# A change to a kernel

A Trainium2 kernel in raw Bass. Each change is traced through the code before it is run; then its result is given, and at the end why.

## The inputs

From the reference program:

~~~python
D_MODEL = 1024
BATCH = 1
SEQ = 2048
DEPTH = 1
N_META = 16
EXPAND = 2
D_MIX = EXPAND * D_MODEL
POOL_WINDOWS = (2, 4, 8, 16)
N_POOL_GROUPS = len(POOL_WINDOWS)
D_POOL = D_MIX // 4
POOL_GROUP = D_POOL // N_POOL_GROUPS
MAX_WINDOW = max(POOL_WINDOWS)
D_SSM = D_MIX - D_POOL
SSM_HEAD_DIM = 64
N_SSM_HEADS = D_SSM // SSM_HEAD_DIM
N_SSM_GROUPS = 4
HEADS_PER_GROUP = N_SSM_HEADS // N_SSM_GROUPS
D_STATE = 128
CONV_WIDTH = 4
CHUNK = 128
D_XBC = D_SSM + 2 * N_SSM_GROUPS * D_STATE
D_IN_PROJ = D_POOL + D_SSM + D_XBC + N_SSM_HEADS
META_PAD = (-N_META) % CHUNK
D_FF = 4 * D_MODEL
EPS = 1e-5
kernel_name = "hymba_pool_ssd_hybrid"
_drawn_inputs = setup_inputs
def setup_inputs(seed: int = 0) -> dict:
    key = jax.random.key(seed)
    ks = jax.random.split(key, 20)
    f32 = jnp.float32
    nrm = lambda k, shape, s: jax.random.normal(k, shape, f32) * s
    dt0 = jnp.exp(jax.random.uniform(ks[8], (DEPTH, N_SSM_HEADS), f32, np.log(1e-3), np.log(1e-1)))
    return {
        "x": nrm(ks[0], (BATCH, SEQ, D_MODEL), 1.0),
        "meta": nrm(ks[1], (N_META, D_MODEL), 1.0),
        "norm_mix_w": 1.0 + nrm(ks[2], (DEPTH, D_MODEL), 0.05),
        "w_in": nrm(ks[3], (DEPTH, D_MODEL, D_IN_PROJ), D_MODEL ** -0.5),
        "pool_w": nrm(ks[4], (DEPTH, N_POOL_GROUPS, POOL_GROUP, POOL_GROUP), POOL_GROUP ** -0.5),
        "pool_scale": 1.0 + nrm(ks[5], (DEPTH, D_POOL), 0.1),
        "conv_w": nrm(ks[6], (DEPTH, CONV_WIDTH, D_XBC), CONV_WIDTH ** -0.5),
        "conv_b": nrm(ks[7], (DEPTH, D_XBC), 0.02),
        "dt_bias": dt0 + jnp.log(-jnp.expm1(-dt0)),
        "a_log": jnp.log(jax.random.uniform(ks[9], (DEPTH, N_SSM_HEADS), f32, 1.0, 16.0)),
        "d_skip": 1.0 + nrm(ks[10], (DEPTH, N_SSM_HEADS), 0.1),
        "ssm_norm_w": 1.0 + nrm(ks[11], (DEPTH, D_SSM), 0.05),
        "w_out": nrm(ks[12], (DEPTH, D_MIX, D_MODEL), D_MIX ** -0.5),
        "norm_ffn_w": 1.0 + nrm(ks[13], (DEPTH, D_MODEL), 0.05),
        "w_ff1": nrm(ks[14], (DEPTH, D_MODEL, D_FF), D_MODEL ** -0.5),
        "w_ff2": nrm(ks[15], (DEPTH, D_FF, D_MODEL), D_FF ** -0.5),
        "norm_f_w": 1.0 + nrm(ks[16], (D_MODEL,), 0.05),
    }
def setup_inputs(seed=0):
    import zlib
    import numpy as np
    out = dict(_drawn_inputs(seed))
    spreads = {}
    factors = {'meta': 2.752, 'conv_b': 2.846}
    for name, (base, spread) in spreads.items():
        noise = np.random.default_rng([zlib.crc32(name.encode()), seed]).standard_normal(out[name].shape)
        drawn = base * np.exp(spread * noise) if base else spread * noise
        out[name] = __import__('jax').numpy.asarray(drawn.astype(out[name].dtype))
    for name, factor in factors.items():
        out[name] = (out[name] * factor).astype(out[name].dtype)
    return out
~~~

## The kernel

This version passes the check below. Parts that the changes do not touch are left out, as marked.

~~~python
from contextlib import ExitStack
import concourse.bass as bass
from concourse import mybir
P = 128
D_MODEL, SEQ, N_META = 1024, 2048, 16
D_POOL, D_SSM, HEAD = 512, 1536, 64
GROUPS, HEADS_PER_GROUP = 4, 6
HEADS = GROUPS * HEADS_PER_GROUP
GW = HEADS_PER_GROUP * HEAD
D_FF = 4096
EPS = 1e-5
FAR = -1e30
COL_Z, COL_X = D_POOL, D_POOL + D_SSM
COL_B = COL_X + D_SSM
COL_C = COL_B + GROUPS * P
COL_DT = COL_C + GROUPS * P
TB = 512
BLOCKS = SEQ // TB
CH = TB // P
KT = D_MODEL // P
CONV_TILES = (D_SSM + 2 * GROUPS * P) // P
# ... lines 22 to 26 left out
RING = 4
# ... lines 28 to 54 left out
    def __init__(self, sem, per_block, start=1):
        self.sem, self.per_block, self.start = sem, per_block, start
# ... lines 57 to 59 left out
class Steps:
    def __init__(self, eng, sem):
        self.eng, self.sem, self.n = eng, sem, 0
    def link(self, ins):
        self.n += 1
        ins.then_inc(self.sem, 1)
        self.eng.wait_ge(self.sem, self.n)
# ... lines 67 to 78 left out
def build(nc, x, meta, norm_mix_w, w_in, pool_w, pool_scale, conv_w, conv_b, dt_bias, a_log,
          d_skip, ssm_norm_w, w_out, norm_ffn_w, w_ff1, w_ff2, norm_f_w, out):
    ctx = ExitStack()
    with ctx:
        def sb(name, shape, dt=F32):
            return ctx.enter_context(nc.sbuf_tensor(name, shape, dt))
        def sem(name):
            return ctx.enter_context(nc.semaphore(name))
        signals = []
# ... lines 88 to 91 left out
        ident = sb("ident", [P, P])
# ... lines 93 to 98 left out
        T_hi_at = nc.sbuf_base
        T_hi = sb("T_hi", [P, 16, TB], F32R)
        T_lo_at = nc.sbuf_base
        T_lo = sb("T_lo", [P, 16, TB], F32R)
        raw_at = nc.sbuf_base
        raw = sb("raw", [P, RING, 1024])
# ... lines 105 to 107 left out
        R0 = nc.sbuf_base
        F = sb("F", [P, F_SIZE])
# ... lines 110 to 120 left out
        S = sb("S", [P, GROUPS, GW])
        hist = sb("hist", [P, CONV_TILES, 3])
        phist = sb("phist", [P, 4, 16])
        tri = sb("tri", [P, P])
        ones = sb("ones", [P, P])
        ident_r = sb("ident_r", [P, P], F32R)
        barred = sb("barred", [P, P], F32R)
        pw = sb("pw", [P, 4, P])
# ... lines 129 to 142 left out
        v, nv, ev, s_, q_, dA, acs, alast = [steps_of[:, i * NB:(i + 1) * NB] for i in range(8)]
        dtt = sb("dtt", [P, NB])
        ea = sb("ea", [P, NB])
        cd = sb("cd", [P, NB])
        dte = sb("dte", [P, NB])
        dtw = dte
        ss, rstd, ssf, r2, neg_half, eps = [small[:, (2 + i) * CH:(3 + i) * CH] for i in range(6)]
        ssy, rsy = small[:, 32:33], small[:, 36:37]
        def at(name, shape, offset, dt=F32):
            return nc.alloc_sbuf_tensor_at(name, shape, dt, offset=offset)
# ... lines 153 to 156 left out
        stage = at("stage", [P, 2, 7, TB], R0 + 32768)
# ... lines 158 to 185 left out
        bank = [ctx.enter_context(nc.psum_tensor(f"bank{i}", [P, 512], F32)) for i in range(4)]
# ... lines 187 to 195 left out
        def per_head(t, c, g, rows=P):
# ... lines 197 to 201 left out
        raw_ready = [sem(f"raw_ready{i}") for i in range(RING)]
# ... lines 203 to 205 left out
        w_loaded = [sem(f"w_loaded{i}") for i in range(RING)]
# ... lines 207 to 282 left out
        w2_loaded = [sem(f"w2_loaded{i}") for i in range(5)]
        w2_sum_ready, w2_hi, w2_lo = sem("w2_sum_ready"), sem("w2_hi"), sem("w2_lo")
        t_loaded = [sem(f"t_loaded{i}") for i in range(2)]
# ... lines 286 to 301 stand in the diff
        m_in = F[0:16, 0:1024]
        m_n = F[0:16, 1024:2048]
        m_tok = F[0:16, 0:2048]
        m_hT = F[:, 2048:2176].rearrange("p (k t) -> p k t", t=16)
        TILES = 16
        m_acc = F[:, 2560:2816].rearrange("p (m t) -> p m t", t=16)
# ... lines 308 to 324 stand in the diff
            return nc.vector.scalar_tensor_tensor(nv[0:rows, 0:n], v[0:rows, 0:n], -1.0,
                                                  v[0:rows, 0:n], ALU.mult, ALU.min)
        def softplus_rest(steps, rows, n, chunks, part=None):
            R, N = slice(0, rows), slice(0, n)
            if part in (0, None):
                steps.link(nc.vector.tensor_scalar(q_[R, N], ev[R, N], 2.0, None, ALU.add))
                steps.link(nc.vector.reciprocal(s_[R, N], q_[R, N]))
                steps.link(nc.vector.tensor_tensor(s_[R, N], s_[R, N], ev[R, N], ALU.mult))
                steps.link(nc.vector.tensor_tensor(q_[R, N], s_[R, N], s_[R, N], ALU.mult))
# ... lines 334 to 348 left out
        def put(sp, N, src):
            sp.dma_start(raw[:, N % RING, :].rearrange("p (k c) -> p k c", c=src.shape[2]),
                         src).then_inc(raw_ready[N % RING], 16)
        def in_unit(n):
            c = unit_column(n)
            return win[:, c:c + P].rearrange("(k p) c -> p k c", p=P)
# ... lines 355 to 361 left out
        def weights_ready(pe, N):
            if N < UNITS:
                pe.wait_ge(w_lo_ready, N + 1)
            else:
                pe.wait_ge(w_loaded[(N - UNITS) % RING], 32 * ((N - UNITS) // RING + 1))
        def high_part(act, N):
            if N >= UNITS:
                return
            act.wait_ge(raw_ready[N % RING], 16 * (N // RING + 1))
# ... lines 371 to 373 left out
            nc.scalar.activation(w_hi[:, N % 2, :], raw[:, N % RING, :], ACT.Copy
                                 ).then_inc(w_hi_ready, 1)
        def low_part(pool, N):
# ... lines 377 to 379 left out
            nc.gpsimd.tensor_tensor(w_lo[:, N % 2, :], raw[:, N % RING, :],
                                    w_hi[:, N % 2, :].bitcast(F32), ALU.subtract
                                    ).then_inc(w_lo_ready, 1)
# ... lines 383 to 388 stand in the diff
                        (norm_mix_w.rearrange("a (t c) -> (a t) c", c=P), 0, 100, 108),
                        (norm_ffn_w.rearrange("a (t c) -> (a t) c", c=P), 0, 108, 116),
                        (pool_scale.rearrange("a (t c) -> (a t) c", c=P), 0, 116, 120),
# ... lines 392 to 420 stand in the diff
                pool.memset(ones[:, :], 1.0).then_inc(c_pool, 1)
                pool.memset(eps[:, :], EPS)
                pool.memset(neg_half[:, :], -0.5).then_inc(c_pool, 1)
                pool.wait_ge(c_pool, 3)
                pool.affine_select(out=ident[:, :], in_=ident[:, :], compare_op=ALU.not_equal,
                                   fill=1.0, base=0, pattern=[[-1, P]], channel_multiplier=1
                                   ).then_inc(c_pool, 1)
                pool.affine_select(out=below[:, :], in_=ones[:, :], compare_op=ALU.is_gt,
                                   fill=0.0, base=0, pattern=[[-1, P]], channel_multiplier=1)
                pool.affine_select(out=tri[:, :], in_=ones[:, :], compare_op=ALU.is_ge,
                                   fill=0.0, base=0, pattern=[[1, P]], channel_multiplier=-1
                                   ).then_inc(c_pool, 1)
                pool.wait_ge(c_act, 1)
                pool.tensor_tensor(rstd[0:16, 0:1], ss[0:16, 0:1], eps[0:16, 0:1], ALU.add
                                   ).then_inc(c_pool, 1)
# ... lines 436 to 450 stand in the diff
                                     ).then_inc(c_act, 1)
# ... lines 452 to 459 stand in the diff
                        act.wait_ge(p_sumsq, t)
# ... lines 461 to 483 stand in the diff
            def _(pe):
                pe.wait_ge(c_pool, 5)
                pe.wait_ge(rows_loaded, 16 * 6)
                nc.tensor.transpose(bank[1][:, 0:120], prow[0:120, 0, :], ident[0:120, 0:120])
                nc.tensor.transpose(bank[1][:, 120:132], prow[0:12, 1, :], ident[0:12, 0:12]
                                    ).then_inc(c_pe, 1)
                pe.wait_ge(c_act, 2)
                for k in range(KT):
                    mm = nc.tensor.transpose(bank[2][:, 16 * k:16 * k + 16],
# ... lines 493 to 559 stand in the diff
                nc.vector.memset(seg_s[:, :, :].bitcast(F32), 0.0)
                steps.link(nc.vector.memset(pick, 0.0))
# ... lines 562 to 567 stand in the diff
                steps.link(nc.vector.tensor_copy(pick[32:56, :], ident[32:56, 32:56]))
                nc.vector.tensor_reduce(head_of[:, 0:HEADS_PER_GROUP],
                                        pick.rearrange("p (g r) -> p r g", g=GROUPS),
                                        mybir.AxisListType.X, ALU.add)
                steps.link(nc.vector.tensor_reduce(
                    in_group[:, :], pick.rearrange("p (g r) -> p g r", g=GROUPS),
                    mybir.AxisListType.X, ALU.add))
                nc.vector.tensor_scalar(not_group[:, :], in_group[:, :], -1.0, None, ALU.mult)
                per_row = head_of[:, 0:HEADS_PER_GROUP]
                nc.vector.tensor_copy(
                    seg_l[64:120, :, :, :],
                    per_row.unsqueeze(1).unsqueeze(3).to_broadcast([56, CH, HEADS_PER_GROUP, P])
                    ).then_inc(c_vec, 1)
                dve.wait_ge(c_pe, 1)
                nc.vector.tensor_scalar(par[:, 0:100], bank[1][:, 0:100], 0.5, None, ALU.mult)
                nc.vector.tensor_copy(par[:, 100:132], bank[1][:, 100:132]).then_inc(c_vec, 1)
                dve.wait_ge(c_vec, 3)
                dve.wait_ge(c_pe, 2)
                nc.vector.tensor_tensor(
# ... lines 587 to 599 stand in the diff
                stage(0)
# ... lines 601 to 621 stand in the diff
                    dst = m_acc if k == 0 else m_tmp
# ... lines 623 to 645 stand in the diff
                    ).then_inc(c_vec, 1)
                stage(5)
                for g in range(GROUPS):
                    dve.wait_ge(c_pe, 6 + g)
                    nc.vector.tensor_copy(S[:, g, :], bank[4 + g][:, 0:GW])
# ... lines 651 to 659 stand in the diff
        LAST = BLOCKS - 1
        PROD = 7 * PAIRS
        PRODS = 2 * PROD
# ... lines 663 to 686 left out
        def w2_quarter(c, name):
            r, nh = int(name[0]) - 1, int(name[1]) - 1
            rows = w_ff2[0, c * 1024:(c + 1) * 1024, nh * 512:(nh + 1) * 512]
# ... lines 690 to 743 left out
        with nc.Block() as block:
            @block.sync
            def _(sp):
# ... lines 747 to 821 left out
                def store_pair(p):
                    half, i = divmod(p, PAIRS)
# ... lines 824 to 877 left out
                def t_load(x):
                    if x >= STEPS2:
                        return
                    q, half = divmod(x, 2)
# ... lines 882 to 884 left out
                    for s in range(2):
                        sp.wait_ge(T_stored[s], 16 * (8 * half + 2 * c + 2))
                    sp.dma_start(t_raw[x % 2][:, :, :], T_scr[half, c, i]
                                 ).then_inc(t_loaded[x % 2], 16)
                def acc_load(name, half):
                    th, nh = int(name[0]) - 1, int(name[1]) - 1
                    r, cols = (2 * half + th) * TB, slice(nh * 512, (nh + 1) * 512)
                    sp.dma_start(acc_th[th][:, half * CH:(half + 1) * CH, cols],
                                 h_scr[r:r + TB, cols].rearrange("(t p) d -> p t d", p=P)
                                 ).then_inc(acc_arrived(name, half)[0], 16)
                for p in range(2 * PAIRS):
# ... lines 896 to 899 left out
                    if p == 2:
                        hT_ready.wait(sp, LAST, KT)
# ... lines 902 to 943 left out
                for x in range(1, STEPS2):
                    if x > 1:
                        t_load(x + 2)
                    q, half = divmod(x, 2)
# ... lines 948 to 953 left out
                    if half == 0 and i == 4:
                        w2_load(4 * c + 7)
                    if half == 0 and i == 5:
                        w2_load(4 * c + 6)
                    if half == 0 and i == 6:
                        w2_load(4 * c + 5)
# ... lines 960 to 966 stand in the diff
                                 ).then_inc(out_stored, 16)
                sp.wait_ge(out_stored, 16 * len(final_tiles))
            @block.gpsimd
            def _(pool):
                steps = Steps(pool, pool_sem)
                def inverse_root(b, dst, src, sums, nsum, count, n_out):
                    sums.wait(pool, b, nsum)
                    steps.link(nc.gpsimd.tensor_tensor(src, src, eps[:, 0:n_out], ALU.add))
                    nc.gpsimd.tensor_tensor(dst, src, neg_half[:, 0:n_out], ALU.pow
                                            ).then_inc(count.sem, 1)
                def right_sum(name, s):
                    n = RIGHT_SUMS.index(name)
                    q11, q12, q22, q21 = [quad[:, i, :, :] for i in range(4)]
                    dst, a, o = {"t1": (t1_at, q12, q11), "t2": (q11, q22, t1_at),
# ... lines 981 to 1028 left out
                def left_sum(p, name):
                    a11, a12, a21, a22 = [left_quarter(p, x) for x in ("11", "12", "21", "22")]
                    s1, s2, s34 = w_sum
                    if name == "s1":
# ... lines 1033 to 1035 left out
                        ins = nc.gpsimd.tensor_tensor(s1[:, :, :], a21, a22, ALU.add)
                    if name == "s2":
# ... lines 1038 to 1040 left out
                        ins = nc.gpsimd.tensor_tensor(s2[:, :, :], s1[:, :, :], a11, ALU.subtract)
# ... lines 1042 to 1058 left out
                def left_low(g):
# ... lines 1060 to 1063 left out
                    hi, lo = w1_slot(g)
                    nc.gpsimd.tensor_tensor(lo, left_source(g), hi.bitcast(F32), ALU.subtract
                                            ).then_inc(w1_lo_pool, 1)
                def bg(j, n):
# ... lines 1068 to 1070 left out
                    dst, a, o = ((0, 1, 0), (1, 2, 1), (2, 2, 0), (3, 2, 3))[n]
# ... lines 1072 to 1092 left out
                def second_sum(c, name):
                    q21, q11, q12, q22 = [w2_quarter_at(c, x) for x in W2_QUARTERS]
                    dst, a, o = {"t1": (q11, q12, q11), "t2": (w2_sum, q22, q11),
# ... lines 1096 to 1111 left out
                for q in range(QX):
# ... lines 1113 to 1115 left out
                    hi, lo = w2_slot(q)
# ... lines 1117 to 1131 left out
            def _(act):
# ... lines 1133 to 1184 left out
                def right_high(i):
                    name = RIGHT[FIRST[i]]
                    hi, lo = right_slot(i)
# ... lines 1188 to 1471 left out
            def _(pe):
# ... lines 1473 to 1486 left out
                def down_unit(b, u, kp, w, bank_free):
                    whi, wlo = [x.rearrange("p (k c) -> p k c", c=512) for x in w]
                    for t in range(CH):
                        if u == 0:
                            bank_free(t)
                        for kk in range(2):
                            tok = slice(t * P, (t + 1) * P)
                            hi, lo = T_hi[:, 2 * kp + kk, tok], T_lo[:, 2 * kp + kk, tok]
# ... lines 1495 to 1520 left out
                def slot1(b, q, g, c):
                    cols = slice(c * P, (c + 1) * P)
# ... lines 1523 to 1582 left out
                for b in range(BLOCKS):
                    hn_lo.wait(pe, b, 0)
                    for k in range(KT):
                        nc.tensor.matmul(bank[2][0:2 * HEADS, :], wdt_both[:, k, :],
                                         hnT_hi[:, k, :], start=(k == 0), stop=False,
                                         skip_group_check=True)
                        mm = nc.tensor.matmul(bank[2][0:HEADS, :], wdt_hi[:, k, :],
                                              hnT_lo[:, k, :], start=False, stop=(k == KT - 1),
                                              skip_group_check=True)
# ... lines 1592 to 1679 left out
                def bank_free(p, m):
# ... lines 1681 to 1690 left out
                    elif p == 1:
                        hT_ready.wait(pe, LAST, KT - 1 if m == 5 else KT)
# ... lines 1693 to 1722 left out
                for x in range(STEPS2):
                    q, half = divmod(x, 2)
# ... lines 1725 to 1727 left out
                    for t in range(CH):
# ... lines 1729 to 1737 left out
                        for k in range(4):
                            for j, (a, w) in enumerate(((thi, whi), (thi, wlo), (tlo, whi))):
                                mm = nc.tensor.matmul(bank[4 * half + t][:, :], a[:, k, tok],
# ... lines 1741 to 1743 left out
                                                      stop=(SECOND[q % 7] not in (1, 6, 5)
                                                            and k == 3 and j == 2),
                                                      skip_group_check=True)
# ... lines 1747 to 1753 stand in the diff
                        return
                    s = n % 2
                    up_evac.wait(dve, b, n + 1)
                    for k in (2, 1, 0):
                        w = par[:, W_CONV + 20 * k + ct:W_CONV + 20 * k + ct + 1]
                        ins = nc.vector.scalar_tensor_tensor(
                            acc[:, s, 0:TB], pre[:, s, k:k + TB], w, acc[:, s, 0:TB],
                            ALU.mult, ALU.add)
# ... lines 1762 to 1764 left out
                def finish(b, n):
# ... lines 1766 to 1790 left out
                    for lev in range(i + 1):
                        sh = 1 << lev
                        lo = first + sh
# ... lines 1794 to 1796 left out
                        else:
                            dst = bufs[lev]
# ... lines 1799 to 1804 left out
                def norm_low(b, k):
                    hn_hi.wait(dve, b, k + 1)
                    nc.vector.scalar_tensor_tensor(
                        hnT_lo[:, k, :], bank[2 + k % 2][:, :],
                        par[:, W_NMIX + k:W_NMIX + k + 1], hnT_hi[:, k, :].bitcast(F32),
                        ALU.mult, ALU.subtract).then_inc(hn_lo.sem, 1)
# ... lines 1811 to 1820 left out
                def running_sums(b, k):
                    nc.vector.tensor_tensor(
# ... lines 1823 to 1825 left out
                        head_of[:, 0:HEADS_PER_GROUP].unsqueeze(2).to_broadcast(
                            [56, HEADS_PER_GROUP, P]), ALU.mult).then_inc(seg_l_ready.sem, 1)
# ... lines 1828 to 1833 left out
                def y_low(b, q):
                    g, c = divmod(q, CH)
                    yT_hi.wait(dve, b, q + 1)
                    for i in range(3):
                        w = par[:, W_NSSM + 3 * g + i:W_NSSM + 3 * g + i + 1]
                        cols = slice(c * P, (c + 1) * P)
# ... lines 1840 to 1843 left out
                def right_low(i):
                    hi, lo = right_slot(i)
# ... lines 1846 to 1960 left out
                def left_low(g):
# ... lines 1962 to 1964 left out
                    hi, lo = w1_slot(g)
                    nc.vector.tensor_tensor(lo, left_source(g), hi.bitcast(F32), ALU.subtract
                                            ).then_inc(w1_lo_dve, 1)
                def c_ops(p, i):
# ... lines 1969 to 1981 left out
                    elif m == 6:
                        dve.wait_ge(c_op, 6 * p + 1)
                        ins = nc.vector.tensor_tensor(u2, ps, p1, ALU.add)
                    elif m == 7:
                        ins = nc.vector.tensor_tensor(u3, ps, p1, ALU.add)
                    elif m == 5:
                        dve.wait_ge(c_op, 6 * p + 3)
                        ins = nc.vector.tensor_tensor(c22, ps, u3, ALU.add)
                    elif m == 4:
                        dve.wait_ge(c_op, 6 * p + 4)
                        ins = nc.vector.tensor_tensor(c21, u3, ps, ALU.subtract)
                    else:
                        ins = nc.vector.tensor_tensor(c12, ps, u2, ALU.add)
                    ins.then_inc(c_op, 1)
                def t_sums(p, first, last):
# ... lines 1997 to 2001 left out
                    for n, (dst, a, o, op) in enumerate(((s1, c12, c22, ALU.add),
# ... lines 2003 to 2009 left out
                        nc.vector.tensor_tensor(dst, a, o, op).then_inc(t_sum, 1)
                def refill_low(r, s):
                    i = REFILL_PLAIN.index(r)
                    hi, lo = right_slot(r)
# ... lines 2014 to 2018 left out
                def t_low(x, s):
# ... lines 2020 to 2023 left out
                    hi, lo = t_slot(x)
# ... lines 2025 to 2027 left out
                def accumulate(x, t):
# ... lines 2029 to 2035 left out
                    for n, (name, sign) in enumerate(todo):
                        if q < 4:
                            dve.wait_ge(*acc_arrived(name, x % 2))
                        dst = tile_of(x, t, name)
                        if sign > 0:
                            ins = nc.vector.tensor_tensor(dst, src, dst, ALU.add)
                        else:
                            ins = nc.vector.tensor_tensor(dst, dst, src, ALU.subtract)
                        if n == len(todo) - 1:
                            ins.then_inc(acc_done, 1)
# ... lines 2046 to 2052 stand in the diff
                for g in range(3):
                    left_low(g)
                for g in range(PRODS):
                    p, i = divmod(g, 7)
# ... lines 2057 to 2103 left out
~~~

## The check

Each version is built for the chip and then run in the instruction-level simulator with its race detector on. The run must end, and the outputs must be finite and agree with the reference within bounds. A version can fail by a data race, a semaphore race, a deadlock, NaN or inf, wrong values, a read of memory that it has not written, or a refusal by the build. The simulator fills memory that was never written with NaN and refuses most reads of bytes that still belong to an earlier tile.

## Change 1, to the kernel above

~~~diff
--- before.py
+++ after.py
@@ -286,16 +286,18 @@
         t_hi, t_lo = sem("t_hi"), sem("t_lo")
         prod2, acc_done = sem("prod2"), sem("acc_done")
         acc_loaded = [sem(f"acc_loaded{i}") for i in range(4)]
-        wf_loaded = sem("wf_loaded")
+        plain_loaded = sem("plain_loaded")
         f_sumsq, f_rstd, f_out, out_stored = sem("f_sumsq"), sem("f_rstd"), sem("f_out"), sem("out_stored")
         dve_sem, pool_sem = sem("dve_step"), sem("pool_step")
+        dve_steps = Steps(None, dve_sem)
         rows_loaded, consts = sem("rows_loaded"), sem("consts")
         c_pool, c_vec, c_act, c_pe = sem("c_pool"), sem("c_vec"), sem("c_act"), sem("c_pe")
         meta_raw = [sem(f"meta_raw{i}") for i in range(RING)]
         meta_used = sem("meta_used")
+        m_hi, m_lo_dve, m_lo_pool = sem("m_hi"), sem("m_lo_dve"), sem("m_lo_pool")
         m_x = sem("m_x")
         m_feat_ps, m_staged = sem("m_feat_ps"), sem("m_staged")
-        p_x, p_sumsq, p_rstd, p_xn = sem("p_x"), sem("p_sumsq"), sem("p_rstd"), sem("p_xn")
+        p_x, p_sumsq, p_xn = sem("p_x"), sem("p_sumsq"), sem("p_xn")
         p_ps, p_hi, p_lo = sem("p_ps"), sem("p_hi"), sem("p_lo")
         win = w_in[0]
         pick = acc[0:56, 0, 0:HEADS]
@@ -308,17 +310,31 @@
         m_pre = F[:, 2880:3184].rearrange("p (m t) -> p m t", t=19)
         m_th = F[:, 3264:3520].rearrange("p (m t) -> p m t", t=16)
         m_tmp = F[:, 3584:3840].rearrange("p (m t) -> p m t", t=16)
-        m_feat = bank[2][:, 0:256].rearrange("p (m t) -> p m t", t=16)
-        m_rest = bank[3][:, 128:256].rearrange("p (m t) -> p m t", t=16)
+        m_feat = bank[4][:, 0:256].rearrange("p (m t) -> p m t", t=16)
+        m_rest = bank[0][:, 0:128].rearrange("p (m t) -> p m t", t=16)
         m_xw = F[0:16, 4096:4096 + D_SSM]
         wdt = F[:, 6084:6276].rearrange("p (k c) -> p k c", c=HEADS)
         below = F[:, 5956:6084]
         prow = F[:, 5700:5956].rearrange("p (s c) -> p s c", c=P)
-        def m_bank(m):
-            return bank[(4, 5, 6, 7, 0, 1)[m // 4]]
+        def m_bank(j):
+            return bank[(4, 5, 6, 7, 0, 1)[j]]
         def m_stage(j):
             o = (0, 512, 1024, 1536, 2880, 3392)[j]
-            return F[0:16, o:o + 512]
+            return F[0:32, o:o + 512]
+        LOW_META_POOL = (2, 5)
+        M_RING = 7
+        m_raw = at("m_raw", [P, 4, 4, TB], T_hi_at)
+        m_both = at("m_both", [P, KT, 32], R0 + 4 * 2176, F32R)
+        m_twice = F[0:32, 2432:2448]
+        def m_position(s):
+            return (2 * (s // KT) + 1) * KT + s % KT
+        def m_load_of(s):
+            return m_position(s) // 4
+        def m_tile(s):
+            return m_raw[:, m_load_of(s) % 4, s % 4, :]
+        def m_parts(s):
+            o = 2 + 2 * (s % M_RING)
+            return T_lo[:, o, :], T_lo[:, o + 1, :]
         def softplus_first(dve, src, rows, n, bias):
             steps = dve
             steps.link(nc.vector.tensor_tensor(v[0:rows, 0:n], src, bias, ALU.add))
@@ -383,6 +399,13 @@
         with nc.Block() as block:
             @block.sync
             def _(sp):
+                def meta_load(i):
+                    j, half = divmod(i, 2)
+                    if i >= 4:
+                        sp.wait_ge(meta_used, 4 * (i - 3))
+                    col = COL_X + j * TB if j < 5 else 0
+                    sp.dma_start(m_raw[:, i % 4, :, :], win[half * TB:(half + 1) * TB, col:col + TB]
+                                 .rearrange("(k p) c -> p k c", p=P)).then_inc(meta_raw[i % 4], 16)
                 sp.dma_start(m_in, meta[:, :]).then_inc(m_x, 16)
                 rows = [(conv_w[0].rearrange("k (t c) -> (k t) c", c=P), 0, 0, 80),
                         (conv_b.rearrange("a (t c) -> (a t) c", c=P), 0, 80, 100),
@@ -392,29 +415,26 @@
                         (ssm_norm_w.rearrange("a (t c) -> (a t) c", c=P), 1, 0, 12)]
                 for src, s, r0, r1 in rows:
                     sp.dma_start(prow[r0:r1, s, :], src).then_inc(rows_loaded, 16)
-                def meta_unit(m):
-                    col = COL_X + m * P if m < CONV_TILES else (m - CONV_TILES) * P
-                    sp.dma_start(raw[:, m % RING, :].rearrange("p (k c) -> p k c", c=P),
-                                 win[:, col:col + P].rearrange("(k p) c -> p k c", p=P)
-                                 ).then_inc(meta_raw[m % RING], 16)
-                for m in range(2):
-                    meta_unit(m)
+                meta_load(0)
+                meta_load(1)
+                sp.dma_start(wdt[:, :, :], win[:, COL_DT:COL_DT + HEADS].rearrange(
+                    "(k p) c -> p k c", p=P)).then_inc(consts, 16)
                 for src, dst in ((dt_bias, dtb), (d_skip, dsk), (a_log, expa)):
                     sp.dma_start(dst[:, :], src[0].partition_broadcast(P)).then_inc(consts, 16)
-                sp.dma_start(wdt[:, :, :], win[:, COL_DT:COL_DT + HEADS].rearrange(
-                    "(k p) c -> p k c", p=P)).then_inc(consts, 16)
+                meta_load(2)
+                meta_load(3)
+                sp.dma_start(h[:, :, :], x[0, 0:TB, :].rearrange("(t p) d -> p t d", p=P)
+                             ).then_inc(p_x, 16)
+                for i in range(4, 12):
+                    meta_load(i)
+                for n in range(RING):
+                    put(sp, n, in_unit(n))
                 for i in range(4):
-                    sp.dma_start(pw[:, i, :], pool_w[0, i]).then_inc(consts, 16)
-                for m in range(2, CONV_TILES + 4):
-                    if m == RING:
-                        sp.dma_start(h[:, :, :], x[0, 0:TB, :].rearrange(
-                            "(t p) d -> p t d", p=P)).then_inc(p_x, 16)
-                    if m >= RING:
-                        sp.wait_ge(meta_used, m - RING + 1)
-                    meta_unit(m)
-                for n in range(RING):
-                    sp.wait_ge(meta_used, 24 - RING + n + 1)
-                    put(sp, n, in_unit(n))
+                    sp.dma_start(pw[:, i, :], pool_w[0, i]).then_inc(plain_loaded, 16)
+                for s in signals:
+                    if s.start:
+                        sp.sem_inc(s.sem, s.start)
+                sp.wait_ge(plain_loaded, 16 * 4)
             @block.gpsimd
             def _(pool):
                 pool.memset(ident[:, :], 0.0).then_inc(c_pool, 1)
@@ -436,15 +456,32 @@
                 pool.wait_ge(c_pool, 6)
                 pool.tensor_tensor(rstd[0:16, 1:2], rstd[0:16, 0:1], neg_half[0:16, 0:1],
                                    ALU.pow).then_inc(c_pool, 1)
+                def meta_low(s):
+                    if s % KT not in LOW_META_POOL:
+                        return
+                    pool.wait_ge(m_hi, s + 1)
+                    hi, lo = m_parts(s)
+                    nc.gpsimd.tensor_tensor(lo, m_tile(s), hi.bitcast(F32), ALU.subtract
+                                            ).then_inc(m_lo_pool, 1)
+                for s in range(KT):
+                    meta_low(s)
                 pool.wait_ge(p_sumsq, CH)
-                pool.tensor_tensor(ssf[:, :], ssf[:, :], eps[:, :], ALU.add).then_inc(p_rstd, 1)
-                pool.wait_ge(p_rstd, 1)
+                pool.tensor_tensor(ssf[:, :], ssf[:, :], eps[:, :], ALU.add).then_inc(c_pool, 1)
+                pool.wait_ge(c_pool, 8)
                 pool.tensor_tensor(r2[:, :], ssf[:, :], neg_half[:, :], ALU.pow
-                                   ).then_inc(p_rstd, 1)
+                                   ).then_inc(c_pool, 1)
+                for s in range(KT, 3 * KT):
+                    meta_low(s)
                 low_part(pool, 0)
                 low_part(pool, 1)
             @block.scalar
             def _(act):
+                def meta_high(s):
+                    i = m_load_of(s)
+                    act.wait_ge(meta_raw[i % 4], 16 * (i // 4 + 1))
+                    if s >= M_RING:
+                        act.wait_ge(meta_used, m_position(s - M_RING) + 1)
+                    nc.scalar.activation(m_parts(s)[0], m_tile(s), ACT.Copy).then_inc(m_hi, 1)
                 act.wait_ge(m_x, 16)
                 nc.scalar.activation(m_n, m_in, ACT.Square, scale=D_MODEL ** -0.5,
                                      accum_out=ss[0:16, 0:1]
@@ -452,8 +489,13 @@
                 act.wait_ge(c_pool, 7)
                 nc.scalar.activation(m_n, m_in, ACT.Copy, scale=rstd[0:16, 1:2]
                                      ).then_inc(c_act, 1)
-                act.wait_ge(consts, 16 * 8)
+                act.wait_ge(consts, 16 * 4)
                 nc.scalar.activation(expa[:, :], expa[:, :], ACT.Exp).then_inc(c_act, 1)
+                for s in range(KT):
+                    meta_high(s)
+                act.wait_ge(c_vec, 6)
+                nc.scalar.activation(ev[0:16, 0:HEADS], nv[0:16, 0:HEADS], ACT.Exp
+                                     ).then_inc(c_act, 1)
                 act.wait_ge(p_x, 16)
                 for t in range(CH):
                     if t:
@@ -461,23 +503,25 @@
                     nc.scalar.activation(pre[:, :, :].rearrange("p s t -> p (s t)")[:, 0:1024],
                                          h[:, t, :], ACT.Square, scale=D_MODEL ** -0.5,
                                          accum_out=ssf[:, t:t + 1]).then_inc(p_sumsq, 1)
-                act.wait_ge(p_rstd, 2)
+                act.wait_ge(c_pool, 9)
                 for t in range(CH):
                     nc.scalar.activation(h[:, t, :], h[:, t, :], ACT.Copy, scale=r2[:, t:t + 1]
                                          ).then_inc(p_xn, 1)
-                act.wait_ge(c_vec, 5)
-                nc.scalar.activation(ev[0:16, 0:HEADS], nv[0:16, 0:HEADS], ACT.Exp
+                for s in range(KT, 2 * KT):
+                    meta_high(s)
+                act.wait_ge(c_vec, 8)
+                nc.scalar.activation(dte[0:16, 0:HEADS], dte[0:16, 0:HEADS], ACT.Exp
                                      ).then_inc(c_act, 1)
                 for k in range(KT):
                     act.wait_ge(p_ps, k + 1)
                     nc.scalar.activation(hnT_hi[:, k, :], bank[2 + k % 2][:, :], ACT.Copy,
                                          scale=par[:, W_NMIX + k:W_NMIX + k + 1]
                                          ).then_inc(p_hi, 1)
-                act.wait_ge(c_vec, 7)
-                nc.scalar.activation(dte[0:16, 0:HEADS], dte[0:16, 0:HEADS], ACT.Exp
-                                     ).then_inc(c_act, 1)
-                act.wait_ge(c_vec, 8)
-                nc.scalar.activation(m_th, m_acc, ACT.Tanh).then_inc(c_act, 1)
+                    if k == 5:
+                        act.wait_ge(c_vec, 9)
+                        nc.scalar.activation(m_th, m_acc, ACT.Tanh).then_inc(c_act, 1)
+                for s in range(2 * KT, 3 * KT):
+                    meta_high(s)
                 high_part(act, 0)
                 high_part(act, 1)
             @block.tensor
@@ -493,67 +537,90 @@
                                              m_n[:, k * P:(k + 1) * P], ident[0:16, 0:16])
                 mm.then_inc(c_pe, 1)
                 pe.wait_ge(c_vec, 4)
-                pe.wait_ge(consts, 16 * 8)
+                def meta_product(t):
+                    j, k = divmod(t, KT)
+                    i = t // 4
+                    out = m_bank(j)
+                    if j % 2 == 0:
+                        pe.wait_ge(meta_raw[i % 4], 16 * (i // 4 + 1))
+                        mm = nc.tensor.matmul(out[0:16, :], m_hT[:, k, :], m_raw[:, i % 4, t % 4, :],
+                                              start=(k == 0), stop=(k == KT - 1))
+                    else:
+                        s = j // 2 * KT + k
+                        on_pool = sum(r % KT in LOW_META_POOL for r in range(s + 1))
+                        if k in LOW_META_POOL:
+                            pe.wait_ge(m_lo_pool, on_pool)
+                        else:
+                            pe.wait_ge(m_lo_dve, s + 1 - on_pool)
+                        hi, lo = m_parts(s)
+                        nc.tensor.matmul(out[0:32, :], m_both[:, k, 0:32], hi, start=(k == 0),
+                                         stop=False, skip_group_check=True)
+                        mm = nc.tensor.matmul(out[0:16, :], m_both[:, k, 0:16], lo, start=False,
+                                              stop=(k == KT - 1), skip_group_check=True)
+                    mm.then_inc(meta_used, 1)
+                def to_features(j):
+                    pe.wait_ge(m_staged, j + 1)
+                    dst = m_feat if j < 4 else m_rest
+                    for i in range(4):
+                        cols = slice(i * P, (i + 1) * P)
+                        if j % 2 == 0:
+                            mm = nc.tensor.transpose(dst[:, (4 * j + i) % TILES, :],
+                                                     m_stage(j)[0:16, cols], ident[0:16, 0:16])
+                        else:
+                            mm = nc.tensor.matmul(dst[:, (4 * j + i) % TILES, :],
+                                                  m_stage(j)[:, cols], m_twice, start=True,
+                                                  stop=True)
+                    return mm
+                for t in range(KT):
+                    meta_product(t)
+                pe.wait_ge(consts, 16 * 4)
                 for k in range(KT):
                     mm = nc.tensor.matmul(bank[1][0:16, 0:HEADS], m_hT[:, k, :], wdt[:, k, :],
                                           start=(k == 0), stop=(k == KT - 1))
                 mm.then_inc(c_pe, 1)
-                def to_features(j):
-                    pe.wait_ge(m_staged, j + 1)
-                    dst = m_feat if j < 4 else m_rest
-                    for i in range(4):
-                        mm = nc.tensor.transpose(dst[:, (4 * j + i) % TILES, :],
-                                                 m_stage(j)[:, i * P:(i + 1) * P],
-                                                 ident[0:16, 0:16])
-                    return mm
-                for m in range(CONV_TILES + 4):
-                    if m == 20:
-                        pe.wait_ge(c_vec, 5)
-                    pe.wait_ge(meta_raw[m % RING], 16 * (m // RING + 1))
-                    for k in range(KT):
-                        mm = nc.tensor.matmul(m_bank(m)[0:16, (m % 4) * P:(m % 4 + 1) * P],
-                                              m_hT[:, k, :],
-                                              raw[:, m % RING, k * P:(k + 1) * P],
-                                              start=(k == 0), stop=(k == KT - 1))
-                    mm.then_inc(meta_used, 1)
-                    if 8 <= m < 16:
-                        k = m - 8
+                pe.wait_ge(c_vec, 5)
+                for t in range(KT, 4 * KT):
+                    meta_product(t)
+                for j in range(4):
+                    mm = to_features(j)
+                mm.then_inc(m_feat_ps, 1)
+                pe.wait_ge(c_vec, 7)
+                nc.tensor.matmul(bank[6][0:16, 32:32 + HEADS], tri[0:16, 0:16],
+                                 dA[0:16, 0:HEADS], start=True, stop=True)
+                nc.tensor.matmul(bank[6][0:16, 64:64 + HEADS], ones[0:16, 0:16],
+                                 dA[0:16, 0:HEADS], start=True, stop=True
+                                 ).then_inc(c_pe, 1)
+                for k in range(KT):
+                    meta_product(4 * KT + k)
+                    if k == 0:
                         pe.wait_ge(p_xn, CH)
-                        if k >= 2:
-                            pe.wait_ge(p_lo, k - 1)
-                        for t in range(CH):
-                            mm = nc.tensor.transpose(bank[2 + k % 2][:, t * P:(t + 1) * P],
-                                                     h[:, t, k * P:(k + 1) * P], ident[:, :])
-                        mm.then_inc(p_ps, 1)
-                    if m == 16:
-                        pe.wait_ge(p_lo, KT)
-                        pe.wait_ge(c_vec, 6)
-                        nc.tensor.matmul(bank[3][0:16, 32:32 + HEADS], tri[0:16, 0:16],
-                                         dA[0:16, 0:HEADS], start=True, stop=True)
-                        nc.tensor.matmul(bank[3][0:16, 64:64 + HEADS], ones[0:16, 0:16],
-                                         dA[0:16, 0:HEADS], start=True, stop=True
-                                         ).then_inc(c_pe, 1)
-                        for j in range(4):
-                            mm = to_features(j)
-                        mm.then_inc(m_feat_ps, 1)
-                    if m == 20:
-                        pe.wait_ge(c_vec, 9)
-                        for i in range(TILES):
-                            mm = nc.tensor.transpose(
-                                bank[4 + i // 4][0:16, (i % 4) * P:(i % 4 + 1) * P],
-                                m_acc[:, i, :], ident[:, :])
-                        mm.then_inc(c_pe, 1)
-                pe.wait_ge(c_vec, 11)
+                    if k >= 2:
+                        pe.wait_ge(p_lo, k - 1)
+                    for t in range(CH):
+                        mm = nc.tensor.transpose(bank[2 + k % 2][:, t * P:(t + 1) * P],
+                                                 h[:, t, k * P:(k + 1) * P], ident[:, :])
+                    mm.then_inc(p_ps, 1)
+                pe.wait_ge(c_vec, 10)
+                for i in range(TILES):
+                    mm = nc.tensor.transpose(
+                        bank[4 + i // 4][0:16, (i % 4) * P:(i % 4 + 1) * P],
+                        m_acc[:, i, :], ident[:, :])
+                mm.then_inc(c_pe, 1)
+                pe.wait_ge(c_vec, 6)
+                for t in range(5 * KT, 6 * KT):
+                    meta_product(t)
+                to_features(4)
+                pe.wait_ge(c_vec, 12)
                 for g in range(GROUPS):
                     mm = nc.tensor.matmul(bank[4 + g][:, 0:GW],
                                           m_tok[:, D_SSM + g * P:D_SSM + (g + 1) * P],
                                           m_xw[:, g * GW:(g + 1) * GW], start=True, stop=True)
                     mm.then_inc(c_pe, 1)
-                to_features(4)
                 to_features(5).then_inc(m_feat_ps, 1)
             @block.vector
             def _(dve):
-                steps = Steps(dve, sem("m_step"))
+                steps = dve_steps
+                steps.eng = dve
                 nc.vector.memset(win_tmp[:, :], 0.0).then_inc(c_vec, 1)
                 nc.vector.memset(m_pre, 0.0)
                 nc.vector.memset(seg_l[:, :, :, :].bitcast(F32), 0.0)
@@ -562,6 +629,7 @@
                 dve.wait_ge(c_pool, 5)
                 nc.vector.tensor_tensor(twice[:, :], ident[0:2 * HEADS, 0:HEADS],
                                         ident[0:2 * HEADS, HEADS:2 * HEADS], ALU.add)
+                nc.vector.tensor_tensor(m_twice, ident[0:32, 0:16], ident[0:32, 16:32], ALU.add)
                 nc.vector.tensor_copy(ident_r[:, :], ident[:, :])
                 nc.vector.tensor_scalar(barred[:, :], below, FAR, None, ALU.mult)
                 nc.vector.tensor_copy(pick[0:24, :], ident[0:24, 0:24])
@@ -587,13 +655,28 @@
                     m_hT, bank[2][:, 0:128].rearrange("p (k t) -> p k t", t=16),
                     par[:, W_NMIX:W_NMIX + KT].unsqueeze(2).to_broadcast([P, KT, 16]),
                     ALU.mult).then_inc(c_vec, 1)
+                dve.wait_ge(c_vec, 4)
+                steps.link(nc.vector.tensor_copy(m_both[:, :, 0:16], m_hT))
+                nc.vector.tensor_tensor(m_both[:, :, 16:32], m_hT,
+                                        m_both[:, :, 0:16].bitcast(F32), ALU.subtract
+                                        ).then_inc(c_vec, 1)
+                def stage(j):
+                    dve.wait_ge(meta_used, KT * (j + 1))
+                    rows = 16 if j % 2 == 0 else 32
+                    nc.vector.tensor_copy(m_stage(j)[0:rows, :], m_bank(j)[0:rows, :]
+                                          ).then_inc(m_staged, 1)
+                def meta_low(s):
+                    if s % KT in LOW_META_POOL:
+                        return
+                    dve.wait_ge(m_hi, s + 1)
+                    hi, lo = m_parts(s)
+                    nc.vector.tensor_tensor(lo, m_tile(s), hi.bitcast(F32), ALU.subtract
+                                            ).then_inc(m_lo_dve, 1)
                 dve.wait_ge(c_pe, 3)
                 softplus_first(steps, bank[1][0:16, 0:HEADS], 16, HEADS, dtb[0:16, :]
                                ).then_inc(c_vec, 1)
-                def stage(j):
-                    dve.wait_ge(meta_used, 4 * j + 4)
-                    nc.vector.tensor_copy(m_stage(j), m_bank(4 * j)[0:16, :]
-                                          ).then_inc(m_staged, 1)
+                for s in range(KT):
+                    meta_low(s)
                 steps.link(nc.vector.tensor_copy(wdt_hi, wdt[:, :, :]))
                 steps.link(nc.vector.tensor_tensor(wdt_lo, wdt[:, :, :],
                                                    wdt_hi.bitcast(F32), ALU.subtract))
@@ -601,21 +684,24 @@
                 stage(1)
                 dve.wait_ge(c_act, 4)
                 softplus_rest(steps, 16, HEADS, 1).then_inc(c_vec, 1)
-                for k in range(KT):
-                    if k == 4:
+                for s in range(KT, 2 * KT):
+                    if s == KT + 4:
                         stage(2)
+                    meta_low(s)
+                stage(3)
+                def norm_low(k):
                     dve.wait_ge(p_hi, k + 1)
                     nc.vector.scalar_tensor_tensor(
                         hnT_lo[:, k, :], bank[2 + k % 2][:, :],
                         par[:, W_NMIX + k:W_NMIX + k + 1], hnT_hi[:, k, :].bitcast(F32),
                         ALU.mult, ALU.subtract).then_inc(p_lo, 1)
-                stage(3)
-                dve.wait_ge(c_pe, 4)
-                steps.link(nc.vector.tensor_copy(acs[0:16, 0:HEADS], bank[3][0:16, 32:32 + HEADS]))
-                nc.vector.tensor_tensor(dte[0:16, 0:HEADS], bank[3][0:16, 64:64 + HEADS],
-                                        acs[0:16, 0:HEADS], ALU.subtract).then_inc(c_vec, 1)
                 dve.wait_ge(m_feat_ps, 1)
                 steps.link(nc.vector.tensor_copy(m_pre[:, :, 3:19], m_feat))
+                nc.vector.tensor_copy(hist[:, 0:TILES, :], m_feat[:, :, 13:16])
+                dve.wait_ge(c_pe, 4)
+                steps.link(nc.vector.tensor_copy(acs[0:16, 0:HEADS], bank[6][0:16, 32:32 + HEADS]))
+                nc.vector.tensor_tensor(dte[0:16, 0:HEADS], bank[6][0:16, 64:64 + HEADS],
+                                        acs[0:16, 0:HEADS], ALU.subtract).then_inc(c_vec, 1)
                 for k in range(4):
                     o = W_CONV + CONV_TILES * k
                     wk = par[:, o:o + TILES].unsqueeze(2).to_broadcast([P, TILES, 16])
@@ -623,23 +709,31 @@
                     steps.link(nc.vector.tensor_tensor(dst, m_pre[:, :, k:k + 16], wk, ALU.mult))
                     if k:
                         steps.link(nc.vector.tensor_tensor(m_acc, m_acc, m_tmp, ALU.add))
+                    norm_low(k)
                 nc.vector.tensor_tensor(
                     m_acc, m_acc, par[:, W_BIAS:W_BIAS + TILES].unsqueeze(2).to_broadcast(
                         [P, TILES, 16]), ALU.add).then_inc(c_vec, 1)
-                nc.vector.tensor_copy(hist[:, 0:TILES, :], m_feat[:, :, 13:16])
+                norm_low(4)
+                dve.wait_ge(c_act, 5)
+                steps.link(nc.vector.tensor_tensor(dtw[0:16, 0:HEADS], dtt[0:16, 0:HEADS],
+                                                   dte[0:16, 0:HEADS], ALU.mult))
+                norm_low(5)
                 dve.wait_ge(c_act, 6)
                 nc.vector.scalar_tensor_tensor(m_acc, m_th, 1.0, m_acc, ALU.add, ALU.mult
                                                ).then_inc(c_vec, 1)
-                dve.wait_ge(c_act, 5)
-                steps.link(nc.vector.tensor_tensor(dtw[0:16, 0:HEADS], dtt[0:16, 0:HEADS],
-                                                   dte[0:16, 0:HEADS], ALU.mult))
+                norm_low(6)
+                norm_low(7)
                 stage(4)
+                for s in range(2 * KT, 2 * KT + 3):
+                    meta_low(s)
                 dve.wait_ge(c_pe, 5)
                 for i in range(4):
                     last = nc.vector.tensor_copy(m_tok[:, i * 512:(i + 1) * 512],
                                                  bank[4 + i][0:16, :])
                 last.then_inc(c_vec, 1)
-                dve.wait_ge(c_vec, 10)
+                dve.wait_ge(c_vec, 11)
+                for s in range(2 * KT + 3, 3 * KT):
+                    meta_low(s)
                 nc.vector.tensor_tensor(
                     by_head(m_xw), by_head(m_tok[:, 0:D_SSM]),
                     dtw[0:16, 0:HEADS].unsqueeze(2).to_broadcast([16, HEADS, HEAD]), ALU.mult
@@ -651,9 +745,6 @@
                 dve.wait_ge(m_feat_ps, 2)
                 nc.vector.tensor_copy(hist[:, TILES:CONV_TILES, :], m_rest[:, 0:4, 13:16])
                 nc.vector.tensor_copy(phist[:, :, :], m_rest[:, 4:8, :])
-                for s in signals:
-                    if s.start:
-                        dve.sem_inc(s.sem, s.start)
         xn = F[:, 4 * TB:4 * TB + CH * D_MODEL].rearrange("p (t d) -> p t d", t=CH)
         x_junk = pre[:, :, :].rearrange("p s t -> p (s t)")[:, 0:D_MODEL]
         x_in = x
@@ -960,7 +1051,7 @@
                         w2_load(4 * c + 8)
                     if (c, i, half) == (3, 1, 0):
                         sp.dma_start(norm_w[:, :], norm_f_w.partition_broadcast(P)
-                                     ).then_inc(wf_loaded, 16)
+                                     ).then_inc(plain_loaded, 16)
                 for n, (x, t) in enumerate(final_tiles):
                     sp.wait_ge(f_out, n + 1)
                     sp.dma_start(out[0, token_rows(FINAL[x], x % 2, t), :], final_tile(n)
@@ -1747,7 +1838,8 @@
                         mm.then_inc(prod2, 1)
             @block.vector
             def _(dve):
-                steps = Steps(dve, dve_sem)
+                steps = dve_steps
+                steps.eng = dve
                 def taps(b, n):
                     ct = None if n is None else conv_tile(n)
                     if ct is None:
@@ -2046,7 +2138,7 @@
                 def final_scale(n):
                     x, t = final_tiles[n]
                     dve.wait_ge(f_rstd, n + 1)
-                    dve.wait_ge(wf_loaded, 16)
+                    dve.wait_ge(plain_loaded, 16 * 5)
                     nc.vector.scalar_tensor_tensor(
                         final_tile(n), final_tile(n), f_stat[:, 1, n:n + 1], norm_w[:, :],
                         ALU.mult, ALU.mult).then_inc(f_out, 1)
~~~

### Trace

1. Hunks in order.
 - Semaphores: `wf_loaded`, `p_rstd` and `m_step` go; `plain_loaded`, `m_hi`, `m_lo_dve` and `m_lo_pool` come. One `dve_steps` object serves both vector streams.
 - Views: `m_feat` moves to bank 4, `m_rest` to bank 0; `m_raw` lies over `T_hi`, parts over `T_lo`, `m_both` and `m_twice` in `F`.
 - SP: twelve `meta_load`s, reordered constants, `sem_inc` moved here.
 - Pool and ACT: split work `meta_low`/`meta_high`, counts `c_pool` 8 and 9.
 - PE: `meta_product`, doubled rows, reordered features.
 - DVE: `m_twice`, `m_both`, `meta_low`, `norm_low` interleaved.
 - Main: `plain_loaded`, shared steps.

2. Space and shapes. `m_raw` is 4·4·512·4 = 32768 bytes, the size of `T_hi` (16·512·4). `m_parts` uses `o = 2 + 2 * (s % 7)`, so rows 2 to 15 of `T_lo`. `m_both` covers floats 2176 to 2432, just after `m_hT` (2048:2176); `m_twice` covers 2432:2448, before `m_acc` at 2560. None overlap. What else may alias `T_hi`/`T_lo` in the preamble is in lines left out.

3. Load mapping. `meta_load(i)` brings j = i//2, half i%2. Product t = 8j+k reads load t//4 = 2j + k//4, tile t%4 = k%4. Load 0 is rows 0:512 of j=0; load 11 is the second half of j=5, column 0 (the pool columns). Split index s=0 gives position 8, s=8 gives 24, s=23 gives 47: exactly j = 1, 3, 5.

4. Can a load overwrite live `m_raw`? Load 4 waits `meta_used` 4, after products 0..3; load 11 waits 32, after products 28..31, which used load 7. `meta_used` rises only on PE, in order t=0..47. For odd j the product waits for its low part, and the low part waits for `m_hi`, so ACT's and the subtractor's reads are behind it too. The second load on each `meta_raw` semaphore is issued only after the first was consumed, so increments cannot mix.

5. Part ring reuse. `meta_high(7)` waits `m_position(0)+1` = 9, product 8 done. s=15 waits 25; s=23 waits 41, product 40. The low part follows `m_hi`. PE's expected counts: s=0 gives `m_lo_dve` 1; s=2 gives `m_lo_pool` 1; s=3 gives `m_lo_dve` 3 (0, 1, 3); s=23 gives pool 6 and DVE 18. DVE issues s in rising order over 0..7, 8..15, 16..18, 19..23. Counts agree.

6. `c_vec` renumbering. Memset 1, `seg_l` 2, `par` 3, `m_hT` 4, `m_both` 5, `softplus_first` 6, `softplus_rest` 7, `dte` 8, bias 9, gate 10, `m_tok` 11, `m_xw` 12. Waits: PE 4, 5, 7, 10, 6, 12; ACT 6, 8, 9; DVE 3, 4, 11. Each names its producer. `c_act` stays at ev 4, dte 5, tanh 6, and DVE takes 4, then 5, then 6. `c_pool` 8 and 9 are one queue's, awaited by Pool and ACT. `c_pe`: 3 dt, 4 sums, 5 tokens, 6..9 states. All hold.

7. Does the order deadlock? ACT does highs 0..7; high 7 needs product 8, which needs low 0. DVE reaches low 0 after `c_pe` 3, and PE gives that after `consts` 64, all four loads of which SP issues before any waiting load. PE then needs `c_vec` 5, set before DVE waits for `c_pe` 3. No cycle.
 Middle: DVE's `stage(1)` needs products 8..15; `softplus_rest` needs `c_act` 4, which ACT gives after high 7. ACT's squares then need Pool's roots; Pool's lows 2 and 5 need only earlier highs. Product 24 needs low 8, issued after `softplus_rest`. `stage(2)` before low 12 needs meta_used 24, free of split work.
 Late: ACT waits `c_vec` 8, DVE waits `c_pe` 4, PE waits `c_vec` 7: satisfied. In j=4, k=2 needs `p_lo` 1, from DVE's `norm_low(0)`, after dte, fed by ACT's loop. At k=5 ACT raises `p_hi` 6 before waiting `c_vec` 9, and DVE sets 9 before `norm_low(4)`. DVE waits tanh only after `norm_low(5)`. Closed.
 Tail: DVE lows 16, 17, then `c_pe` 5, which PE raises before j=5; then lows 19, 20, 22, 23, 23 needing product 40. `stage(5)` needs 48 and follows `m_xw`; PE's last feature step waits for it and the states before it do not.

8. PSUM. Could bank 4 be overwritten while still in use? `to_features(0)` waits `m_staged` 1, after j=0 was copied. The dA sums land in bank 6 after `m_staged` 4, so `stage(2)` has read it. Token transposes to banks 4..7 wait `c_vec` 10, later than DVE's reads of `m_feat` and bank 6, on a FIFO engine. `m_rest` in bank 0 follows `m_staged` 5; j=5 in bank 1 waits `c_vec` 6, after the dt read. Interleaved transposes during j=4 go to banks 2/3, not its bank 0. Transfers of 2/3 between PE, ACT and DVE are held by `p_ps`, `p_hi`, `p_lo`.

9. Accumulation of the split products. The first writes rows 0:32 with `start`; the next adds to rows 0:16 with `start=False`. The Trainium skill's PSUM page says the first flag clears the whole bank for the quadrant and a write sets the bits per column, so both row sets accumulate over k. `stage` copies 32 rows exactly for odd j, and 16 written rows for even j. Then stage.T @ `m_twice` sums rows t and t+16, giving hi·hi + hi·lo + lo·hi; `m_twice` is written before `c_vec` 2, well before PE's wait of 4.

10. `F` reuse. `m_stage(0..3)` covers `m_in` and `m_n`, whose last readers ended before `c_vec` 4. `m_stage(4)` (2880:3392) covers `m_pre` and part of `m_th`, both already read by the gating instruction on DVE. `m_tok` overwrites the stages after `c_pe` 5, behind PE's features. `m_stage(5)` covers `m_th` and `m_tmp`, finished.

11. Same-engine reads after writes. `m_both`'s low part follows a linked copy and `wait_ge(c_vec, 4)`. The gate waits `c_act` 6, which implies `c_vec` 9. `dtw` waits `c_act` 5. `m_xw` waits 11. The new operands start at partition 0; Pool touches only SBUF. No gap appears.

12. Moved constants. `dtb`, `dsk`, `a_log`, `wdt` make 64 on `consts`, awaited by ACT and PE; DVE gets `dtb` through `c_pe` 3. `pw` is awaited by SP at 64 on `plain_loaded`; `norm_w` makes 80 = `16 * 5`. `sem_inc` on SP occurs inside the same block, before the main block. `put` writes `raw`, which the meta path no longer uses. `dve_steps` keeps n while `dve_sem` keeps its value, so later links wait for true totals.

13. Semaphores: three removed, four added, one net; the total cannot be formed from the printed lines.

14. Weighing: no certain fault was found. The riskiest new access is the low part reading an `m_raw` slot about to be reloaded, closed by the product's `m_lo` wait before `meta_used`. Residual doubt is hidden aliasing of `T_hi`/`T_lo` and the semaphore count. The forecast is a pass.

Verdict before the run: it passes the check (chance of passing: 84 in 100).

### Result

The version failed with a data race.

~~~text
RaceCondition: Single-core race (core 0)
WRITE(F) without proper synchronization with prior op READ(F) which is DVE instruction #76, but this WRITE is only synchronized with DVE instructions through #75.
Prior Instruction I-707 : DVE TensorScalarPtr wait:S[c_act]>=6 out=[dt.float32@F_set+2560:[[6672, 128], [1, 256]]] in=[dt.float32@F_set+3264:[[6672, 128], [1, 256]], 1, dt.float32@F_set+2560:[[6672, 128], [1, 256]]] op0=AluOpType.add reverse0=False op1=AluOpType.mult reverse1=False apply_transpose=False is_tensor_scalar_addr=False is_scalar_tensor_tensor=True is_tensor_tensor_scan=False negate_second_output=False  update:S[c_vec]++1
Current Instruction I-713 : DVE TensorCopy wait:S[meta_used]>=40 out=[dt.float32@F_set+2880:[[6672, 16], [1, 512]]] in=[dt.float32@bank0_set:[[512, 16], [1, 512]]]  update:S[m_staged]++1
~~~

## Trying a fix

I-707 is the gate: it reads `m_th` (`F` 3264:3520) and gives `c_vec` its tenth increment. I-713 is the copy in `stage(4)`, which writes rows 0:16 of `F` 2880:3392. They share columns 3264:3392. Queue order does not prove the read finished; the copy's waits reach only DVE instruction 75, while the gate is 76. Formerly the linked `dtw` multiply stood between gate and `stage(4)` and ordered them. The change moved that link before the gate, leaving only `norm_low(6)` and `norm_low(7)`, which wait for `p_hi`, and the `meta_used` wait, none of which depends on the gate. A repair needs a wait for `c_vec` 10 before `stage(4)`; this place keeps the new interleaving. `stage(5)`, over `m_th` and `m_tmp`, already follows the wait for `c_vec` 11.

~~~diff
--- before.py
+++ after.py
@@ -724,4 +724,5 @@
                 norm_low(6)
                 norm_low(7)
+                dve.wait_ge(c_vec, 10)
                 stage(4)
                 for s in range(2 * KT, 2 * KT + 3):
~~~

The tenth increment of `c_vec` is the gate's own completion, so the wait orders its read of `m_th` before the copy. The gate is already issued and needs nothing later, so no cycle arises, and no count changes. The later copies of the preamble, the parts and the shared `Steps` object showed no second gap when retraced. What remains is a fault that this stop hid in the tail or in left-out aliasing; a pass is likely. Chance of passing: 85 in 100.

The patched version passed the check.

The run confirms that DVE's wait for `c_vec` 10 before `stage(4)` closes the race and that no fault hidden behind it fails the check; the patched version was not run on a chip. The patch cures the fault with one real ordering and keeps the whole change. It gives up only overlap of the copy with the gate's completion. The same wait could stand directly after the gate, at the cost of holding back `norm_low(6)` too.

## Why change 1 failed

The deciding rule is the message's: on DVE, issue order does not order a later write after an earlier read of the same bytes; a wait or an explicit drain has to. Before the change the wait inside `steps.link` of the `dtw` product gave that order.

A chip is probably unharmed: the Trainium skill's PSUM page gives VectorE's queue as strict FIFO, and by its VectorE page one intervening DVE op removed the measured stale reads. Two stand here, but that measurement is read-after-write.

The trace in hindsight. Step 10 found the overlap and closed it wrongly: `m_stage(4)` covers "part of `m_th`, both already read by the gating instruction on DVE". It took DVE issue order for completion of the read. Step 11 then ended "No gap appears" although it never asked which wait stands between the gate and `stage(4)`. The diff shows the answer, since it deletes `steps.link(... dtw ...)` from just before `stage(4)` and adds it above the gate.

The `m_pre` half of step 10 holds in its outcome, though not for the reason given: the gate never reads `m_pre`, the tap products do, and they are linked. Step 7's "ACT's squares then need Pool's roots" is reversed, since Pool's roots wait for the squares (`p_sumsq`) and ACT's scaled copies wait for the roots (`c_pool` 9); its finding of no deadlock stands, and the patched version ran to its end. The counts in steps 3, 5 and 6 recount correctly. Step 14 named the `m_raw` reload as the riskiest access, while the shared scratch in `F` was the place that failed.

To carry over. When a change moves a linked instruction on DVE, list each later write to reused scratch and name the wait or explicit drain that proves completion of the last read of those bytes, same engine included. Issue order alone on DVE does not satisfy the race detector.
